# Rescheduling of vector and GpSimd background work around the c, b and a projection phases of the hybrid attention block

A Trainium2 kernel in Tile, reviewed for correctness before it was run.

## The reference

~~~python
import math
import jax, jax.numpy as jnp
from jax import lax
import numpy as np
D_MODEL = 1024
BATCH = 1
SEQ = 512
DEPTH = 1
HEAD_DIM = 64
DIFF_HEADS = 4
DIFF_V_DIM = 2 * HEAD_DIM
DSA_HEADS = 4
DSA_LATENT = 128
DSA_V_DIM = 64
IDX_HEADS = 8
IDX_DIM = 32
DSA_TOPK_MAX = 256
MOBA_HEADS = 4
MOBA_BLOCK = 256
MOBA_TOPK_MAX = 3
N_BUCKETS = 32
MAX_DISTANCE = 128
N_BIAS_HEADS = DIFF_HEADS + DSA_HEADS + MOBA_HEADS
D_FF = 4 * D_MODEL
Q_BLOCK = 128
MOBA_Q_CHUNK = 32
EPS = 1e-6
A_Q = DIFF_HEADS * 2 * HEAD_DIM
A_K = DIFF_HEADS * 2 * HEAD_DIM
A_V = DIFF_HEADS * DIFF_V_DIM
B_Q = DSA_HEADS * DSA_LATENT
B_KV = DSA_LATENT
B_IQ = IDX_HEADS * IDX_DIM
B_IK = IDX_DIM
B_IW = IDX_HEADS
C_QKV = MOBA_HEADS * HEAD_DIM
G_COLS = 3 * D_MODEL
SPLIT_SIZES = (A_Q, A_K, A_V, B_Q, B_KV, B_IQ, B_IK, B_IW, C_QKV, C_QKV, C_QKV, G_COLS)
IN_COLS = A_Q + A_K + A_V + B_Q + B_KV + B_IQ + B_IK + B_IW + 3 * C_QKV + G_COLS
kernel_name = 'hybrid_gated_diff_dsa_moba_block'
def rmsnorm(x, g):
    xf = x.astype(jnp.float32)
    y = xf * lax.rsqrt(jnp.mean(xf * xf, axis=-1, keepdims=True) + EPS)
    return y.astype(x.dtype) * g
def split_cols(p):
    out = []
    off = 0
    for n in SPLIT_SIZES:
        out.append(p[..., off:off + n])
        off += n
    return out
def t5_bucket(dist):
    max_exact = N_BUCKETS // 2
    n = jnp.maximum(dist, 0)
    nf = jnp.maximum(n, 1).astype(jnp.float32)
    large = max_exact + (jnp.log(nf / max_exact) / math.log(MAX_DISTANCE / max_exact)
                         * (N_BUCKETS - max_exact)).astype(jnp.int32)
    large = jnp.minimum(large, N_BUCKETS - 1)
    return jnp.where(n < max_exact, n, large)
def diff_attention(q, k, v, lam, lam_init, subln_g, bias_a):
    B, S, H = q.shape[0], q.shape[1], q.shape[2]
    E = v.shape[-1]
    kpos = jnp.arange(S)
    scale = HEAD_DIM ** -0.5
    bias_t = bias_a.T
    def block(i):
        q0 = i * Q_BLOCK
        qb = lax.dynamic_slice_in_dim(q, q0, Q_BLOCK, axis=1)
        qpos = q0 + jnp.arange(Q_BLOCK)
        dist = qpos[:, None] - kpos[None, :]
        bias = bias_t[:, t5_bucket(dist)]
        logits = jnp.einsum('bqhmd,bkhmd->bhmqk', qb, k).astype(jnp.float32) * scale + bias[None, :, None]
        logits = jnp.where(dist >= 0, logits, -jnp.inf)
        p = jax.nn.softmax(logits, axis=-1)
        attn = p[:, :, 0] - lam * p[:, :, 1]
        return jnp.einsum('bhqk,bkhe->bqhe', attn.astype(v.dtype), v)
    o = lax.map(block, jnp.arange(S // Q_BLOCK))
    o = jnp.moveaxis(o, 0, 1).reshape(B, S, H, E)
    o = rmsnorm(o, subln_g) * (1.0 - lam_init)
    return o.reshape(B, S, H * E)
def dsa_attention(q_lat, kv_lat, iq, ik, iw, w_uv, bias_b):
    B, S, H, R = q_lat.shape
    topk = min(DSA_TOPK_MAX, S // 4)
    kpos = jnp.arange(S)
    bidx = jnp.arange(B)[:, None, None]
    hidx = jnp.arange(H)[None, None, :, None]
    bias_t = bias_b.T
    idx_scale = (IDX_HEADS ** -0.5) * (IDX_DIM ** -0.5)
    def block(i):
        q0 = i * Q_BLOCK
        qpos = q0 + jnp.arange(Q_BLOCK)
        qb = lax.dynamic_slice_in_dim(q_lat, q0, Q_BLOCK, axis=1)
        iqb = lax.dynamic_slice_in_dim(iq, q0, Q_BLOCK, axis=1)
        iwb = lax.dynamic_slice_in_dim(iw, q0, Q_BLOCK, axis=1)
        causal = qpos[:, None] >= kpos[None, :]
        s_idx = jax.nn.relu(jnp.einsum('bqhd,bkd->bqhk', iqb, ik))
        score = jnp.einsum('bqhk,bqh->bqk', s_idx, iwb).astype(jnp.float32) * idx_scale
        score = jnp.where(causal[None], score, -jnp.inf)
        _, sel = lax.top_k(score, topk)
        dist = qpos[None, :, None] - sel
        valid = dist >= 0
        kv_sel = kv_lat[bidx, sel]
        logits = jnp.einsum('bqhr,bqkr->bqhk', qb, kv_sel).astype(jnp.float32) * (R ** -0.5)
        bias = bias_t[hidx, t5_bucket(dist)[:, :, None, :]]
        logits = jnp.where(valid[:, :, None, :], logits + bias, -jnp.inf)
        p = jax.nn.softmax(logits, axis=-1)
        return jnp.einsum('bqhk,bqkr->bqhr', p.astype(kv_sel.dtype), kv_sel)
    o = lax.map(block, jnp.arange(S // Q_BLOCK))
    o = jnp.moveaxis(o, 0, 1).reshape(B, S, H, R)
    o = jnp.einsum('bshr,hre->bshe', o, w_uv)
    return o.reshape(B, S, H * DSA_V_DIM)
def moba_attention(q, k, v, bias_c):
    B, S, H, Dh = q.shape
    nb = -(-S // MOBA_BLOCK)
    sp = nb * MOBA_BLOCK
    pad = ((0, 0), (0, sp - S), (0, 0), (0, 0))
    k_bh = jnp.pad(k, pad).reshape(B, nb, MOBA_BLOCK, H, Dh).transpose(0, 3, 1, 2, 4)
    v_bh = jnp.pad(v, pad).reshape(B, nb, MOBA_BLOCK, H, Dh).transpose(0, 3, 1, 2, 4)
    k_mean = jnp.mean(k_bh, axis=3)
    topb = min(MOBA_TOPK_MAX, nb)
    bias_t = bias_c.T
    bi = jnp.arange(B)[:, None, None, None]
    hi = jnp.arange(H)[None, :, None, None]
    hi5 = jnp.arange(H)[None, :, None, None, None]
    blk_ids = jnp.arange(nb)
    in_blk = jnp.arange(MOBA_BLOCK)
    scale = Dh ** -0.5
    def chunk(i):
        q0 = i * MOBA_Q_CHUNK
        qpos = q0 + jnp.arange(MOBA_Q_CHUNK)
        j = q0 // MOBA_BLOCK
        qc = lax.dynamic_slice_in_dim(q, q0, MOBA_Q_CHUNK, axis=1).transpose(0, 2, 1, 3)
        gate = jnp.einsum('bhqd,bhnd->bhqn', qc, k_mean).astype(jnp.float32)
        gate = jnp.where(blk_ids < j, gate, -jnp.inf)
        _, sel = lax.top_k(gate, topb)
        sel_valid = sel < j
        k_sel = k_bh[bi, hi, sel]
        v_sel = v_bh[bi, hi, sel]
        lp = jnp.einsum('bhqd,bhqnkd->bhqnk', qc, k_sel).astype(jnp.float32) * scale
        dist_p = qpos[None, None, :, None, None] - (sel[..., None] * MOBA_BLOCK + in_blk)
        lp = lp + bias_t[hi5, t5_bucket(dist_p)]
        lp = jnp.where(sel_valid[..., None], lp, -jnp.inf).reshape(B, H, MOBA_Q_CHUNK, topb * MOBA_BLOCK)
        k_own = lax.dynamic_slice_in_dim(k_bh, j, 1, axis=2)[:, :, 0]
        v_own = lax.dynamic_slice_in_dim(v_bh, j, 1, axis=2)[:, :, 0]
        lo = jnp.einsum('bhqd,bhkd->bhqk', qc, k_own).astype(jnp.float32) * scale
        dist_o = qpos[:, None] - (j * MOBA_BLOCK + in_blk)[None, :]
        lo = jnp.where(dist_o >= 0, lo + bias_t[:, t5_bucket(dist_o)][None], -jnp.inf)
        p = jax.nn.softmax(jnp.concatenate([lp, lo], axis=-1), axis=-1)
        pp = p[..., :topb * MOBA_BLOCK].reshape(B, H, MOBA_Q_CHUNK, topb, MOBA_BLOCK)
        po = p[..., topb * MOBA_BLOCK:]
        o = (jnp.einsum('bhqnk,bhqnkd->bhqd', pp.astype(v.dtype), v_sel)
             + jnp.einsum('bhqk,bhkd->bhqd', po.astype(v.dtype), v_own))
        return o.transpose(0, 2, 1, 3)
    o = lax.map(chunk, jnp.arange(S // MOBA_Q_CHUNK))
    return jnp.moveaxis(o, 0, 1).reshape(B, S, H * Dh)
def setup_inputs(seed: int = 0) -> dict:
    key = jax.random.key(seed)
    ks = jax.random.split(key, 20)
    def nrm(k, shape, s):
        return jax.random.normal(k, shape, jnp.float32) * s
    return {
        'x': nrm(ks[0], (BATCH, SEQ, D_MODEL), 1.0),
        'c': nrm(ks[1], (BATCH, D_MODEL), 1.0),
        'rel_bias': nrm(ks[2], (N_BUCKETS, N_BIAS_HEADS), 0.5),
        'ada_w': nrm(ks[3], (DEPTH, D_MODEL, 6 * D_MODEL), D_MODEL ** -0.5),
        'ada_b': nrm(ks[4], (DEPTH, 6 * D_MODEL), 0.02),
        'norm_mix': 1.0 + nrm(ks[5], (DEPTH, D_MODEL), 0.02),
        'w_in': nrm(ks[6], (DEPTH, D_MODEL, IN_COLS), D_MODEL ** -0.5),
        'gate_b': nrm(ks[7], (DEPTH, G_COLS), 0.02),
        'diff_lambda': nrm(ks[8], (DEPTH, 4, HEAD_DIM), 0.1),
        'diff_subln': 1.0 + nrm(ks[9], (DEPTH, DIFF_V_DIM), 0.02),
        'dsa_kv_norm': 1.0 + nrm(ks[10], (DEPTH, DSA_LATENT), 0.02),
        'dsa_w_uv': nrm(ks[11], (DEPTH, DSA_HEADS, DSA_LATENT, DSA_V_DIM), DSA_LATENT ** -0.5),
        'w_br_a': nrm(ks[12], (DEPTH, A_V, D_MODEL), A_V ** -0.5),
        'w_br_b': nrm(ks[13], (DEPTH, DSA_HEADS * DSA_V_DIM, D_MODEL), (DSA_HEADS * DSA_V_DIM) ** -0.5),
        'w_br_c': nrm(ks[14], (DEPTH, C_QKV, D_MODEL), C_QKV ** -0.5),
        'w_o': nrm(ks[15], (DEPTH, D_MODEL, D_MODEL), D_MODEL ** -0.5),
        'norm_mlp': 1.0 + nrm(ks[16], (DEPTH, D_MODEL), 0.02),
        'w_ff1': nrm(ks[17], (DEPTH, D_MODEL, D_FF), D_MODEL ** -0.5),
        'w_ff2': nrm(ks[18], (DEPTH, D_FF, D_MODEL), D_FF ** -0.5),
        'norm_final': 1.0 + nrm(ks[19], (D_MODEL,), 0.02),
    }
def reference(x, c, rel_bias, ada_w, ada_b, norm_mix, w_in, gate_b, diff_lambda, diff_subln,
              dsa_kv_norm, dsa_w_uv, w_br_a, w_br_b, w_br_c, w_o, norm_mlp, w_ff1, w_ff2,
              norm_final):
    B, S, _ = x.shape
    bias_tab = rel_bias.astype(jnp.float32)
    bias_a = bias_tab[:, :DIFF_HEADS]
    bias_b = bias_tab[:, DIFF_HEADS:DIFF_HEADS + DSA_HEADS]
    bias_c = bias_tab[:, DIFF_HEADS + DSA_HEADS:]
    cond = jax.nn.silu(c)
    for l in range(DEPTH):
        mod = (cond @ ada_w[l] + ada_b[l]).reshape(B, 6, D_MODEL)[:, :, None, :]
        shift1, scale1, gate1 = mod[:, 0], mod[:, 1], mod[:, 2]
        shift2, scale2, gate2 = mod[:, 3], mod[:, 4], mod[:, 5]
        u = rmsnorm(x, norm_mix[l]) * (1.0 + scale1) + shift1
        aq, ak, av, bq, bkv, biq, bik, biw, cq, ck, cv, g = split_cols(u @ w_in[l])
        lam_init = 0.8 - 0.6 * math.exp(-0.3 * l)
        dl = diff_lambda[l].astype(jnp.float32)
        lam = jnp.exp(jnp.sum(dl[0] * dl[1])) - jnp.exp(jnp.sum(dl[2] * dl[3])) + lam_init
        y_a = diff_attention(aq.reshape(B, S, DIFF_HEADS, 2, HEAD_DIM),
                             ak.reshape(B, S, DIFF_HEADS, 2, HEAD_DIM),
                             av.reshape(B, S, DIFF_HEADS, DIFF_V_DIM),
                             lam, lam_init, diff_subln[l], bias_a) @ w_br_a[l]
        y_b = dsa_attention(bq.reshape(B, S, DSA_HEADS, DSA_LATENT),
                            rmsnorm(bkv, dsa_kv_norm[l]),
                            biq.reshape(B, S, IDX_HEADS, IDX_DIM), bik, biw,
                            dsa_w_uv[l], bias_b) @ w_br_b[l]
        y_c = moba_attention(cq.reshape(B, S, MOBA_HEADS, HEAD_DIM),
                             ck.reshape(B, S, MOBA_HEADS, HEAD_DIM),
                             cv.reshape(B, S, MOBA_HEADS, HEAD_DIM), bias_c) @ w_br_c[l]
        gates = jax.nn.sigmoid(g + gate_b[l]).reshape(B, S, 3, D_MODEL)
        merged = gates[:, :, 0] * y_a + gates[:, :, 1] * y_b + gates[:, :, 2] * y_c
        x = x + gate1 * (merged @ w_o[l])
        u2 = rmsnorm(x, norm_mlp[l]) * (1.0 + scale2) + shift2
        h = jnp.square(jax.nn.relu(u2 @ w_ff1[l]))
        x = x + gate2 * (h @ w_ff2[l])
    return rmsnorm(x, norm_final)
_drawn_inputs = setup_inputs
def setup_inputs(seed=0):
    import zlib
    import numpy as np
    out = dict(_drawn_inputs(seed))
    spreads = {}
    factors = {'norm_mix': 5.567,
     'gate_b': 8.0,
     'diff_lambda': 2.851,
     'diff_subln': 34.745,
     'dsa_kv_norm': 8.0,
     'norm_mlp': 11.762,
     'norm_final': 23.559}
    for name, (base, spread) in spreads.items():
        noise = np.random.default_rng([zlib.crc32(name.encode()), seed]).standard_normal(out[name].shape)
        drawn = base * np.exp(spread * noise) if base else spread * noise
        out[name] = __import__('jax').numpy.asarray(drawn.astype(out[name].dtype))
    for name, factor in factors.items():
        out[name] = (out[name] * factor).astype(out[name].dtype)
    return out
~~~

## The kernel before

This version passed the check below.

Parts that the change does not touch are left out, as marked.

~~~python
import math
from collections import deque
from contextlib import ExitStack
from itertools import chain, islice
import numpy as np
import concourse.bass as bass
import concourse.tile as tile
from concourse import mybir
from concourse.masks import make_identity
from concourse._compat import with_exitstack
F32 = mybir.dt.float32
F32R = mybir.dt.float32r
AF = mybir.ActivationFunctionType
ALU = mybir.AluOpType
AX = mybir.AxisListType
PSUM = bass.MemoryType.PSUM
S = 512
D = 1024
NT = 4
KT = 8
NEG = -1.0e30
TAKEN = -3.0e38
EPS = 1e-6
N_BUCKETS = 32
MAX_DISTANCE = 128
def bucket_onehot():
# ... lines 27 to 35 left out
    for m in range(640):
        if dist[m] >= 0:
            t[b[m], m] = 1.0
        else:
            t[32, m] = NEG
    return t
class Flow:
    def __init__(self):
        self.count = self.seq = 0
        self.events = []
        self.side = deque()
        self.fill = deque()
        self.every = 1
    def at(self, after, fn):
        self.seq += 1
        self.events.append((self.count + after, self.seq, fn))
    def tick(self):
        self.count += 1
        due = sorted(e for e in self.events if e[0] <= self.count)
        if due:
            self.events = [e for e in self.events if e[0] > self.count]
            for e in due:
                e[2]()
        if self.fill and self.count % self.every == 0:
            self.fill.popleft()()
    def pull(self, gen, n):
        for _ in range(n):
            if next(gen, self) is self:
                return
            self.tick()
    def run(self, *gens):
        for gen in gens:
            for i, _ in enumerate(gen):
                self.tick()
                if self.side and i % 4 == 3:
                    self.side.popleft()()
    def flush(self):
        while self.side:
            self.side.popleft()()
        while self.events:
            e = min(self.events)
            self.events.remove(e)
            e[2]()
    def mix(self, gen, n, steps):
        runs = 3 * (len(steps) + 2)
        given = 0
# ... lines 82 to 84 left out
        for r in range(runs):
# ... lines 86 to 89 left out
            upto = n * (r + 1) // runs
            self.pull(gen, upto - given)
            given = upto
            part(k, "BED"[p])
            if self.side:
                self.side.popleft()()
@with_exitstack
def block_kernel(ctx: ExitStack, tc: tile.TileContext, x, c, rel_bias, ada_w, ada_b, norm_mix, w_in,
                 gate_b, diff_lambda, diff_subln, dsa_kv_norm, dsa_w_uv, w_br_a, w_br_b, w_br_c, w_o,
                 norm_mlp, w_ff1, w_ff2, norm_final, onehot, out):
    nc = tc.nc
    x, out = x[0], out[0]
    ada_w, w_in, w_o = ada_w[0], w_in[0], w_o[0]
    w_br_a, w_br_b, w_br_c = w_br_a[0], w_br_b[0], w_br_c[0]
    w_ff1, w_ff2 = w_ff1[0], w_ff2[0]
    const = ctx.enter_context(tc.tile_pool(name="const", bufs=1))
    small = ctx.enter_context(tc.tile_pool(name="small", bufs=8))
    wp = ctx.enter_context(tc.tile_pool(name="wp", bufs=2))
    big = ctx.enter_context(tc.tile_pool(name="big", bufs=4))
    ps = ctx.enter_context(tc.tile_pool(name="ps", bufs=1, space=PSUM))
    dram = ctx.enter_context(tc.tile_pool(name="dram", bufs=1, space=bass.MemoryType.DRAM))
    ctx.enter_context(tc.manual_schedule())
    flow = Flow()
    banks = {"mm": 2, "S": 3, "T": 1, "O": 2}
    def bank(tag, name):
        return ps.tile([128, 512], F32, tag=tag, name=name, bufs=banks[tag])
    def big_tile(name, dt=F32, shape=(128, 8, 512)):
        return big.tile(list(shape), dt, tag="big", name=name)
    def s1(name, w=1):
        return small.tile([128, w], F32, tag=f"s{w}", name=name)
    def cols(w, c0, n=256):
        return w[:, c0:c0 + n].rearrange("(k p) c -> p k c", p=128)
    def rows(w, r0, nk, c0, n):
        return w[r0:r0 + nk * 128, c0:c0 + n].rearrange("(k p) c -> p k c", p=128)
    chunks = {}
    def add(name, w, c0):
        chunks[name] = (cols(w, c0), 8, 256)
    def add_gates(n, br):
        for g in range(4):
            add(f"g{n}{g}", w_in, 3240 + br * 1024 + g * 256)
    for j in range(2):
        add(f"b{j}", w_in, 2048 + 256 * j)
# ... lines 132 to 140 left out
    for j in (0, 2, 1, 3):
        add(f"a{j}", w_in, 256 * j)
    chunks["brb"] = (rows(w_br_b, 0, 2, 0, 1024), 2, 1024)
    add_gates("a", 0)
    for g in range(2):
# ... lines 146 to 151 left out
    NG = 8
    PRODUCTS = (1, 5, 7, 6, 2, 3, 4)
    for g in range(NG):
        for q in range(2):
            add(f"f1{g}{q}", w_ff1, g * 512 + q * 256)
        if g % 2 and g < NG - 1:
            for n in PRODUCTS:
                chunks[f"p{g // 2}{n}"] = (None, 4, 512)
# ... lines 160 to 164 left out
    def fetch(i, pieces=1):
        if i >= len(order) or order[i] in raws or chunks[order[i]][0] is None:
            return
        src, a, b = chunks[order[i]]
        raw = wp.tile([128, a, b], F32, tag="raw", name=f"raw_{order[i]}")
# ... lines 170 to 173 left out
    def split_hi(i, p, pieces=2, pool=None):
# ... lines 175 to 177 left out
        _, a, b = chunks[n]
        if p == 0 and pool:
            both = pool.tile([128, 5120], F32R, tag="acc", name=f"hl_{n}")
            parts[n] = tuple(both[:, j * a * b:(j + 1) * a * b].rearrange("p (a b) -> p a b", a=a) for j in range(2))
        elif p == 0:
            parts[n] = (wp.tile([128, a, b], F32R, tag="hi", name=f"hi_{n}"),
                        wp.tile([128, a, b], F32R, tag="lo", name=f"lo_{n}"))
        sl = slice(p * a // pieces, (p + 1) * a // pieces)
        nc.scalar.activation(parts[n][0][:, sl], raws[n][:, sl], AF.Copy)
    def split_lo(i, p, pieces=2, eng=None):
        if i >= len(order):
            return
        n = order[i]
        a = chunks[n][1]
        sl = slice(p * a // pieces, (p + 1) * a // pieces)
        if eng is None and n in ("bra1", "wo00"):
            eng = (nc.vector, nc.gpsimd)[p]
        if eng is None:
            eng = nc.gpsimd if n[0] in "cg" and n != "c0" or n in ("a2", "a1", "a3", "brb") else nc.vector
        eng.tensor_tensor(parts[n][1][:, sl], raws[n][:, sl], parts[n][0][:, sl].bitcast(F32),
                          op=ALU.subtract)
    def use(name, when=(2, 5, 7, 12)):
        i = order.index(name)
        fetch(i + 2)
        if i + 1 < len(order) and order[i + 1] not in parts:
            flow.at(when[0], lambda: split_hi(i + 1, 0))
            flow.at(when[1], lambda: split_hi(i + 1, 1))
            flow.at(when[2], lambda: split_lo(i + 1, 0))
            flow.at(when[3], lambda: split_lo(i + 1, 1))
        return parts[name]
    crow = const.tile([8, 128], F32, name="crow")
    nc.sync.dma_start(crow, c.rearrange("o (r p) -> (o r) p", p=128))
    ident = const.tile([128, 128], F32, name="ident")
    make_identity(nc, ident)
    eps = const.tile([128, 1], F32, name="eps")
    nc.vector.memset(eps, EPS)
    ones = const.tile([128, 1], F32, name="ones")
    nc.vector.memset(ones, 1.0)
    dl = const.tile([128, 2, 2, 64], F32, name="dl")
    rb = const.tile([33, 12], F32, name="rb")
    nc.vector.memset(rb, 0.0)
    nc.vector.memset(rb[32:33, :], 1.0)
    nc.gpsimd.dma_start(rb[0:32, :], rel_bias)
    C_NM, C_AB, C_GB, C_SUB, C_KVN, C_ALL = 0, 8, 56, 80, 81, 82
    vrow = const.tile([C_ALL, 128], F32, name="vrow")
# ... lines 223 to 225 left out
    st = start.enter_context(tc.tile_pool(name="st", bufs=1))
    oh = st.tile([33, 640], F32, name="oh")
    nc.gpsimd.dma_start(oh, onehot)
    xt = big_tile("xt", shape=(128, 4, 1024))
    for t in range(NT):
        nc.sync.dma_start(xt[:, t], x[t * 128:(t + 1) * 128])
    for r0, src, n in small_rows:
        nc.gpsimd.dma_start(vrow[r0:r0 + n], src.rearrange("o (r p) -> (o r) p", p=128))
    QS = order[:3]
    SHARES = ((0, 2), (2, 4), (4, 6), (6, 8))
    ada = {}
    for n in QS:
        pool, tag = (st, "") if n == "b1" else (wp, "raw")
        raws[n] = pool.tile([128, 8, 256], F32, tag=tag or "raw1", name=f"raw_{n}")
    def fetch_share(q):
        k0, k1 = SHARES[q]
        n, c0 = (k1 - k0) * 128, k0 * 128
        ada[q] = st.tile([128, 8, 2, 256], F32, tag="ada", name=f"ada{q}", bufs=2)[:, :, :, 0:n]
        if n == 128:
            for g in range(2):
                for sl in range(2):
                    nc.sync.dma_start(ada[q][:, 4 * g:4 * g + 4, sl, :], rows(ada_w, g * 512, 4, sl * 1024 + c0, n))
        else:
            for k in range(KT):
                nc.sync.dma_start(ada[q][:, k], ada_w[k * 128:(k + 1) * 128, 0:2048].rearrange(
                    "p (s c) -> p s c", s=2)[:, :, c0:c0 + n])
        for name in QS:
            nc.sync.dma_start(raws[name][:, k0:k1], chunks[name][0][:, k0:k1])
    for q in range(2):
        fetch_share(q)
    vcol = const.tile([128, C_ALL], F32, name="vcol")
    cond = const.tile([128, 8], F32, name="cond")
    le = const.tile([128, 2], F32, name="le")
    nlam = const.tile([128, 1], F32, name="nlam")
    lam_init = 0.8 - 0.6 * math.exp(-0.0)
    xnT = big_tile("xnT")
    junk = st.tile([128, 1024], F32, name="junk")
# ... lines 263 to 276 left out
    def x_copy(t):
        for g in range(2):
            dst = xnT[:, 4 * g:4 * g + 4, t * 128:(t + 1) * 128]
            srcv = xtp[t, g].rearrange("p (k q) -> p k q", k=4)
            if g == 0 and t < 2:
                nc.vector.tensor_copy(dst, srcv)
            else:
                nc.scalar.activation(dst, srcv, AF.Copy)
    ab = const.tile([128, 2, 8], F32, name="ab")
# ... lines 286 to 289 left out
    def mod_sums(q, ks):
        n = 128 * (SHARES[q][1] - SHARES[q][0])
        if 0 in ks:
            gsum[q] = [st.tile([128, 2, 256], F32, tag=f"gsum{i}", name=f"gsum{q}{i}", bufs=2)[:, :, 0:n]
                       for i in range(2)]
        for k in ks:
            acc, src = gsum[q][k % 2], ada[q][:, k]
            if k < 2:
                nc.scalar.activation(acc, src, AF.Copy, scale=cond[:, k:k + 1])
            else:
                nc.vector.scalar_tensor_tensor(acc, src, cond[:, k:k + 1], acc, op0=ALU.mult, op1=ALU.add)
        if KT - 1 in ks:
# ... lines 302 to 320 left out
    def make_ul(q):
        uts = {k: st.tile([128, 512], F32, tag="ut", name=f"ut{k}", bufs=2) for k in range(*SHARES[q])}
# ... lines 323 to 326 left out
    def split_share(q, names):
        ks = slice(*SHARES[q])
        for n in names:
            if n not in parts and n == "b1":
                both = st.tile([128, 2, 8, 256], F32R, name="hl_b1")
                parts[n] = (both[:, 0], both[:, 1])
            elif n not in parts:
                parts[n] = tuple(wp.tile([128, 8, 256], F32R, tag=t, name=f"{t}_{n}") for t in ("hi", "lo"))
# ... lines 335 to 359 left out
    tab = dram.tile([12, 640], F32, name="tab")
    tabw = [dram.tile([4, 128, 640], F32, name=f"tabw{g}") for g in range(3)]
    ts = st.tile([12, 640], F32, name="ts")
# ... lines 363 to 385 left out
    LAST = len(SHARES) - 1
# ... lines 387 to 424 left out
    at = att.enter_context(tc.tile_pool(name="at", bufs=1))
    def kv_tile(name, dt=F32):
        return at.tile([128, 512], dt, tag="kv", name=name, bufs=14)
    def p_tile(name, dt=F32):
        return at.tile([128, 512], dt, tag="P", name=name, bufs=5)
    def o_tile(name):
        return at.tile([128, 512], F32R, tag="o", name=name, bufs=8)
    def load_bias(h, pool=None, bufs=2):
        tt = (pool or at).tile([128, 512], F32, tag="T", name=f"T{h}", bufs=bufs)
# ... lines 434 to 436 left out
    def proj(name, chunk, j, evac, tag="mm"):
# ... lines 438 to 440 left out
        for k in range(KT):
# ... lines 442 to 448 left out
            yield
    def proj_chunk(chunk, evacs, when=(2, 5, 7, 12)):
        use(chunk, when)
        for j in range(2):
# ... lines 453 to 455 left out
    kst = at.tile([96, 512], F32R, tag="kst", name="kst")
    kl = p_tile("kl", F32R)
    iwr = p_tile("iwr")
    iw = const.tile([128, 32], F32, name="iw")
# ... lines 460 to 495 left out
    cmask = at.tile([128, 512], F32, tag="T", name="cmask", bufs=2)
    nc.gpsimd.memset(cmask, 0.0)
    nc.gpsimd.affine_select(out=cmask, in_=cmask, compare_op=ALU.is_ge, fill=NEG, base=384,
                            pattern=[[-1, 512]], channel_multiplier=1)
    kvt, kvnT = kv_tile("kvt"), kv_tile("kvnT")
# ... lines 501 to 523 left out
    flow.side.extend([iw_turn, kv1, kv2, kv3, lambda: None, kv4, kv5])
    flow.run(proj_chunk("bq1", [put_bq(2), put_bq(3)], (14, 18, 26, 32)))
    sc = [None] + [at.tile([128, 128 * (i + 1)], F32, tag=f"sc{i}", name=f"sc{i}") for i in range(1, 4)]
    rel = {}
# ... lines 528 to 535 left out
    def index_sum(h, i):
        def fn():
            w = 128 * (i + 1)
            nc.vector.scalar_tensor_tensor(sc[i], rel[h, i][:, 0:w], iw[:, 8 * i + h:8 * i + h + 1],
                                           cmask[:, 512 - w:] if h == 0 else sc[i], op0=ALU.mult, op1=ALU.add)
        return fn
    def best(i):
# ... lines 543 to 551 left out
    for n in range(len(pairs) + 2):
        if n < len(pairs):
            flow.fill.append(index_product(*pairs[n]))
        if n >= 2:
            flow.fill.append(index_sum(*pairs[n - 2]))
    for rnd in range(16):
        for i in range(1, 4):
            flow.fill.append(best(i))
        for i in range(1, 4):
            flow.fill.append(take(i))
    flow.fill.extend([mask(i) for i in range(1, 4)])
    flow.every = 2
    cx = {}
    def put_c(j, k):
        def evac(p):
            t = cx[j, k] = kv_tile(f"c{j}{k}")
            nc.scalar.activation(t, p, AF.Copy, scale=0.125 if j == 0 else 1.0)
            if j == 2:
                flow.at(9, lambda: turn(t, k))
        return evac
    def turn(t, k):
        tp = bank("T", f"cvp{k}")
        for q in range(NT):
            nc.tensor.transpose(tp[:, q * 128:(q + 1) * 128], t[:, q * 128:(q + 1) * 128], ident)
        cx[2, k] = kv_tile(f"cv{k}")
        nc.scalar.activation(cx[2, k], tp, AF.Copy)
    nc.sync.dma_start(dl, bass.AP(tensor=diff_lambda.tensor, offset=diff_lambda.offset,
                                  ap=[[0, 128], [128, 2], [64, 2], [1, 64]]))
    def lam():
        nc.vector.tensor_tensor(dl[:, :, 0, :], dl[:, :, 0, :], dl[:, :, 1, :], op=ALU.mult)
        nc.vector.tensor_reduce(le, dl[:, :, 0, :], axis=AX.X, op=ALU.add)
        nc.scalar.activation(le, le, AF.Exp)
        nc.vector.scalar_tensor_tensor(nlam, le[:, 1:2], -lam_init, le[:, 0:1], op0=ALU.add, op1=ALU.subtract)
    bias = {}
    mo = ExitStack()
    mt = mo.enter_context(tc.tile_pool(name="mt", bufs=1))
    for j in range(3):
        if j == 2:
            flow.side.append(lam)
        flow.run(proj_chunk(f"c{j}", [put_c(j, 0), put_c(j, 1)]))
        if j == 1:
            for h in (8, 9):
                bias[h] = load_bias(h, mt, 4)
        spread_bias((2, 1, 0)[j])
    def softmax(name, sp, w, bias):
        p = p_tile(f"P{name}")
        nm, sm = s1(f"nm{name}"), s1(f"sm{name}")
        nc.vector.tensor_tensor_reduce(out=p[:, 0:w], in0=sp[:, 0:w], in1=bias, op0=ALU.add, op1=ALU.min,
                                       scale=-1.0, scalar=3.0e38, accum_out=nm)
        def exp():
            nc.scalar.activation(p[:, 0:w], p[:, 0:w], AF.Exp, bias=nm, scale=-1.0, accum_out=sm)
        return p, sm, exp
    def transposes(name, p, w):
        tp = bank("T", f"tp{name}")
        for j in range(w // 128):
            nc.tensor.transpose(tp[:, j * 128:(j + 1) * 128], p[:, j * 128:(j + 1) * 128], ident)
        return tp
    def pt_copy(name, tp, w):
        pt = at.tile([128, 512], F32, tag="PT", name=f"PT{name}", bufs=2)
# ... lines 611 to 642 left out
    zs = {}
    def gates(name, br):
        z = zs[name] = big_tile(f"z{name}")
        def put(cc):
            return lambda p: nc.scalar.activation(z[:, cc], p, AF.Identity,
                                                  bias=vcol[:, C_GB + 8 * br + cc:C_GB + 8 * br + cc + 1])
        for g in range(4):
            yield from proj_chunk(f"g{name}{g}", [put(2 * g), put(2 * g + 1)],
                                  (16,20,22,26) if name == "a" and g == 3 else (2, 5, 7, 12))
    def sigmoid(z, c0, n=4):
        return lambda: nc.scalar.activation(z[:, c0:c0 + n], z[:, c0:c0 + n], AF.Sigmoid)
    def branch(name, o, nk, put):
        chs = [n for n in order if n.startswith(f"br{name}")]
        per = 8 // len(chs)
        for ch in chs:
            wh, wl = use(ch)
            for k4 in range(per):
                cc = chs.index(ch) * per + k4
                cs = slice(k4 * 128, (k4 + 1) * 128)
                dst = bank("mm", f"y{name}{cc}")
                for k in range(nk):
                    oh_, ol_ = o[k]
                    nc.tensor.matmul(dst, wh[:, k, cs], oh_, start=k == 0, stop=False)
                    yield
                    nc.tensor.matmul(dst, wh[:, k, cs], ol_, start=False, stop=False)
                    yield
                    nc.tensor.matmul(dst, wl[:, k, cs], oh_, start=False, stop=k == nk - 1)
                    if k == nk - 1:
                        flow.at(1, lambda dst=dst, cc=cc: put(cc, dst))
                    yield
    def token_major(names, lh, ll, plan, evac, pname, when):
        ws = [use(names[0], when[0]), None]
        for group in plan:
            dst = {t: bank("mm", f"{pname}{t}") for t in group}
            for g in range(2):
# ... lines 678 to 680 left out
                for t in group:
                    tsl = slice(t * 128, (t + 1) * 128)
                    for k in range(4):
                        a, b = lh[:, 4 * g + k, tsl], ll[:, 4 * g + k, tsl]
                        nc.tensor.matmul(dst[t], a, wh[:, k], start=g == 0 and k == 0, stop=False)
                        yield
                        nc.tensor.matmul(dst[t], a, wl[:, k], start=False, stop=False)
                        yield
                        nc.tensor.matmul(dst[t], b, wh[:, k], start=False, stop=g == 1 and k == 3)
                        if g == 1 and k == 3:
                            flow.at(1, lambda t=t: evac(t, dst[t]))
                        yield
    ocb, oc = {}, [None, None]
    steps = []
    def pair_steps(pr, i):
# ... lines 696 to 699 left out
        def S():
            if pr == 0 and i == 1:
                for h in (10, 11):
                    bias[h] = load_bias(h, mt, 4)
            if pr == 1 and i == 2:
                bias[4] = load_bias(4)
            for hh, rs in enumerate(rows_):
                v["s", hh] = bank("S", f"sc{pr}{i}{hh}")
                nc.tensor.matmul(v["s", hh][:, 0:w], cx[0, pr][rs, qs], cx[1, pr][rs, 0:w], start=True, stop=True)
        def V():
            if pr not in ocb:
                ocb[pr] = bank("O", f"oc{pr}")
            for j in range(i + 1):
                for hh, rs in enumerate(rows_):
                    nc.tensor.matmul(ocb[pr][rs, qs], cx[2, pr][:, j * 128 + rs.start:j * 128 + rs.stop],
                                     v["pt", hh][:, j * 128:(j + 1) * 128], start=j == 0, stop=j == i)
# ... lines 716 to 739 left out
    M = zs["c"]
    flow.run(gen)
    flow.side.extend([sigmoid(M, 0), sigmoid(M, 4)])
    av = [None] * 4
    def put_v(t, p):
        av[t] = kv_tile(f"av{t}")
        nc.scalar.activation(av[t], p, AF.Copy)
    flow.every = 2
    PAIR = ((0, 3, 6, 12), (50, 54, 58, 62))
    flow.run(token_major(["av0", "av1"], uh, ul, ((0, 1), (2, 3)), put_v, "p_av", PAIR))
    flow.flush()
    def put_yc(cc, p):
        nc.vector.tensor_tensor(M[:, cc], M[:, cc], p, op=ALU.mult)
    flow.run(branch("c", oc, 2, put_yc))
    while flow.fill:
        flow.fill.popleft()()
    mo.close()
    ap_ = att.enter_context(tc.tile_pool(name="ada", bufs=1))
    mod = dram.tile([4, 1024], F32, name="mod")
    todo = [(g, q, k) for g in range(2) for q in range(4) for k in range(KT)]
    ach, accs = {}, {}
    def ada_fetch(n):
        if n < len(todo):
            g, q, k = todo[n]
            c0 = 2048 + g * 2048 + q * 512
            ach[n] = ap_.tile([128, 512], F32, tag="ch", name=f"adch{n}", bufs=4)
            nc.sync.dma_start(ach[n], ada_w[k * 128:(k + 1) * 128, c0:c0 + 512])
    def ada_step(n):
        def fn():
            g, q, k = todo[n]
            ada_fetch(n + 3)
            if k == 0 and q == 0:
                accs[g] = ap_.tile([128, 4, 512], F32, tag="acc", name=f"adacc{g}")
            acc = accs[g][:, q]
            if k == 0:
                nc.vector.tensor_scalar(acc, ach[n], cond[:, 0:1], None, op0=ALU.mult)
            else:
                nc.vector.scalar_tensor_tensor(acc, ach[n], cond[:, k:k + 1], acc, op0=ALU.mult, op1=ALU.add)
        return fn
    mbs = {}
    def ada_rows(g):
        def fn():
            mb = mbs[g] = ap_.tile([128, 512], F32, tag="mb", name=f"mb{g}", bufs=1)
            nc.gpsimd.memset(mb, 0.0)
            for q in range(4):
                c0 = 2048 + g * 2048 + q * 512
                nc.sync.dma_start(mb[32 * q:32 * q + 1, :], ada_b[:, c0:c0 + 512])
        return fn
    def ada_end(g):
# ... lines 789 to 801 left out
    for n in range(len(todo)):
        flow.fill.append(ada_step(n))
        if n % 32 == 20:
            flow.fill.append(ada_rows(n // 32))
        if n % 32 == 31:
            flow.fill.extend([lambda: None] * 4 + [ada_end(n // 32)])
    flow.every = 6
    wuv = const.tile([128, 4, 64], F32, name="wuv")
    nc.sync.dma_start(wuv, dsa_w_uv[0].rearrange("h r e -> r h e"))
    tms, olb, oub, ob = {}, {}, {}, [None, None]
    steps = []
    def make_tm(h, i):
        if i > 0:
            w = 128 * (i + 1)
            tms[h, i] = at.tile([128, 512], F32, tag="tm", name=f"tm{h}{i}", bufs=2)
            nc.gpsimd.tensor_tensor(tms[h, i][:, 0:w], bias[4 + h][:, 512 - w:], sc[i], op=ALU.add)
    for h in range(4):
        pr, hh = divmod(h, 2)
        def o_of(h=h):
            if h not in olb:
                olb[h] = bank("O", f"ol{h}")
            return olb[h]
        def after(h=h, pr=pr, hh=hh):
# ... lines 825 to 832 left out
            def f3():
                ob[pr] = split_ps(f"ob{pr}", oub[pr])
            flow.side.extend([f1, lambda: None, f2] + ([lambda: None, f3] if hh else []))
        for i in range(NT):
            def pre(h=h, i=i):
                if i == 0:
                    n = 5 + h if h < 3 else 0
                    bias[n] = load_bias(n)
                if i < 3:
                    make_tm(h, i + 1)
            steps.append(step(
                f"b{h}", i, lambda h=h: bq[h], lambda: kvnT, slice(0, 128),
                lambda i, w, h=h: tms[h, i][:, 0:w] if i else bias[4 + h][:, 512 - w:],
                lambda j: kvt[:, j * 128:(j + 1) * 128], o_of, slice(0, 128), pre, after if i == 3 else None))
    ax = {}
    def put_a(j, k):
        def evac(p):
            ax[j, k] = kv_tile(f"a{j}{k}")
            nc.scalar.activation(ax[j, k], p, AF.Copy, scale=0.125 if j < 2 else 1.0)
        return evac
    gen = chain(gates("b", 1), *[proj_chunk(f"a{j}", [put_a(j, 0), put_a(j, 1)]) for j in (0, 2)])
    flow.mix(gen, 272, steps)
    zb = zs["b"]
    flow.run(gen)
    flow.side.extend([sigmoid(zb, 0), sigmoid(zb, 4)])
    flow.flush()
    def put_yb(cc, p):
        nc.vector.tensor_tensor(zb[:, cc], zb[:, cc], p, op=ALU.mult)
        nc.gpsimd.tensor_tensor(M[:, cc], M[:, cc], zb[:, cc], op=ALU.add)
    oab, oa = {}, [None] * 4
    sums = {h: (s1(f"oss{h}", 4), s1(f"or{h}", 4)) for h in range(4)}
    def diff_step(h, i):
        w = 128 * (i + 1)
        j, kk = divmod(h, 2)
        v = {}
        def S():
            if i == 0 and h < 3:
                bias[h + 1] = load_bias(h + 1)
            for m in range(2):
                rs = slice(64 * m, 64 * m + 64)
                v["s", m] = bank("S", f"sa{h}{i}{m}")
                nc.tensor.matmul(v["s", m][:, 0:w], ax[j, kk][rs, i * 128:(i + 1) * 128], ax[2 + j, kk][rs, 0:w],
                                 start=True, stop=True)
        def B():
            for m in range(2):
                v["p", m], v["sum", m], v["exp", m] = softmax(f"a{h}{i}{m}", v["s", m], w, bias[h][:, 512 - w:])
        def Ex():
# ... lines 880 to 902 left out
    oss = const.tile([128, 4, NT], F32, name="oss")
    oats = {}
    def diff_end(h):
# ... lines 906 to 911 left out
        def f2():
            junk = at.tile([128, 512], F32, tag="tm", name=f"oj{h}", bufs=2)
# ... lines 914 to 924 left out
                                    op0=ALU.mult, op1=ALU.mult)
    def diff_turn(h):
        oats[h] = bank("S", f"oat{h}")
        for i in range(NT):
            qs = slice(i * 128, (i + 1) * 128)
            nc.tensor.transpose(oats[h][:, qs], heads[h][:, qs], ident)
    def diff_split(h):
        of = at.tile([128, 512], F32, tag="tm", name=f"of{h}", bufs=2)
        nc.scalar.activation(of, oats[h], AF.Copy, scale=vcol[:, C_SUB:C_SUB + 1])
        oa[h] = split_ps(f"oa{h}", of)
    def diff_last(n):
        def fn():
            for part, h in ((diff_split, n - 2), (diff_turn, n - 1), (diff_norm, n)):
                if 0 <= h < 4:
                    part(h)
        return fn
    steps = [diff_step(h, i) for h in range(4) for i in range(NT)]
    gen = chain(*[proj_chunk(f"a{j}", [put_a(j, 0), put_a(j, 1)], (20, 24, 26, 30)) for j in (1, 3)],
                branch("b", ob, 2, put_yb), gates("a", 0))
    flow.mix(gen, 268, steps)
    za = zs["a"]
    flow.side.extend([diff_root, lambda: None] + [diff_last(n) for n in range(6)] + [sigmoid(za, 0, 2), sigmoid(za, 2, 2)])
    flow.run(gen)
    flow.flush()
    while flow.fill:
        flow.fill.popleft()()
    flow.at(4, sigmoid(za, 4, 2))
    flow.at(8, sigmoid(za, 6, 2))
    mh, ml = big_tile("mh", F32R), big_tile("ml", F32R)
    def put_ya(cc, p):
        nc.vector.tensor_tensor(za[:, cc], za[:, cc], p, op=ALU.mult)
        nc.vector.tensor_tensor(M[:, cc], M[:, cc], za[:, cc], op=ALU.add)
        nc.scalar.activation(mh[:, cc], M[:, cc], AF.Copy)
        flow.at(4, lambda: nc.gpsimd.tensor_tensor(ml[:, cc], M[:, cc], mh[:, cc].bitcast(F32), op=ALU.subtract))
    flow.run(branch("a", oa, 4, put_ya))
    flow.flush()
    att.close()
    post = ctx.enter_context(tc.tile_pool(name="post", bufs=1))
    mixing = ExitStack()
    mx = mixing.enter_context(tc.tile_pool(name="mx", bufs=1))
    def bcast(pool, name, src):
        t = pool.tile([128, 1024], F32, name=f"bc_{name}")
        nc.gpsimd.dma_start(t, bass.AP(tensor=src.tensor, offset=src.offset, ap=[[0, 128], [1, 1024]]))
        return t
    x1 = mx.tile([128, 4, 1024], F32, name="x1")
    x1d = dram.tile([S, D], F32, name="x1d")
    g1 = bcast(mx, "g1", mod[0:1])
    for t in range(NT):
        nc.gpsimd.dma_start(x1[:, t], x[t * 128:(t + 1) * 128])
    a2 = bcast(mx, "a2", mod[2:3])
    nmb = bcast(mx, "nm", norm_mlp)
    b2 = bcast(mx, "b2", mod[1:2])
# ... lines 977 to 982 left out
    def put_x1(h):
        def evac(t, p):
            xs, ss = x1[:, t, hs(h)], sq[t]
            tt = mx.tile([128, 512], F32, tag="t5", name=f"ot{h}{t}", bufs=3)
            nc.vector.tensor_tensor(tt, p, g1[:, hs(h)], op=ALU.mult)
            nc.gpsimd.tensor_tensor(xs, xs, tt, op=ALU.add)
            def square():
                nc.scalar.activation(tt, xs, AF.Square, accum_out=ss[:, h:h + 1])
# ... lines 991 to 993 left out
            if h == 0:
                flow.at(14, lambda: nc.vector.tensor_scalar(ss[:, 0:1], ss[:, 0:1], 1.0 / D, EPS, op0=ALU.mult,
                                                            op1=ALU.add))
            else:
                flow.at(14, lambda: norm2(t))
                for g in range(2):
# ... lines 1000 to 1002 left out
    def norm2(t):
        r = sq[t][:, 1:2]
        nc.vector.reciprocal(r, r)
        for g in range(2):
            tn = tns[t, g] = mx.tile([128, 512], F32, tag="tn", name=f"tn{t}{g}", bufs=4)
            nc.vector.scalar_tensor_tensor(tn, x1[:, t, hs(g)], r, a2[:, hs(g)], op0=ALU.mult, op1=ALU.mult)
            nc.gpsimd.tensor_tensor(tn, tn, b2[:, hs(g)], op=ALU.add)
    def turn2(t, g):
        tp = tps[t, g] = bank("S", f"u2p{t}{g}")
        for k in range(4):
            nc.tensor.transpose(tp[:, k * 128:(k + 1) * 128], tns[t, g][:, k * 128:(k + 1) * 128], ident)
    def split2(t, g):
# ... lines 1015 to 1017 left out
        nc.vector.tensor_tensor(u2l[:, 4 * g:4 * g + 4, t * 128:(t + 1) * 128], tv, dh.bitcast(F32), op=ALU.subtract)
    flow.run(token_major(["wo00", "wo01"], mh, ml, ((0, 1), (2, 3)), put_x1(0), "po0", PAIR))
    nc.vector.scalar_tensor_tensor(a2, a2, 1.0, nmb, op0=ALU.add, op1=ALU.mult)
    i0 = order.index("f100")
    flow.at(18, lambda: nc.scalar.activation(sq_early, eps, AF.Sqrt))
    for i, pool, when in ((i0, post, (30, 34, 38, 42)), (i0 + 1, None, (75, 79, 82, 99))):
# ... lines 1024 to 1026 left out
        parts[order[i]] = None
    flow.run(token_major(["wo10", "wo11"], mh, ml, ((0, 1), (2, 3)), put_x1(1), "po1", PAIR))
    def ff1(g, evac):
        for q in range(2):
            wh, wl = use(f"f1{g}{q}")
            plan(f"f1{g}{q}")
            for k in range(2):
# ... lines 1034 to 1036 left out
                for i in range(KT):
                    nc.tensor.matmul(dst, wh[:, i, cs], u2h[:, i], start=i == 0, stop=False)
                    yield
                    nc.tensor.matmul(dst, wh[:, i, cs], u2l[:, i], start=False, stop=False)
                    yield
                    nc.tensor.matmul(dst, wl[:, i, cs], u2h[:, i], start=False, stop=i == KT - 1)
                    if i == KT - 1:
                        flow.at(1, lambda f=f, dst=dst: evac(g, f, dst))
                    yield
    def ff1_halves(g, evac, between):
        dst = [bank(("O", "mm")[f // 2], f"pf{g}{f}") for f in range(4)]
        for half in range(2):
# ... lines 1049 to 1051 left out
            for q in range(2):
                wh, wl = use(f"f1{g}{q}", (20, 24, 28, 34)) if half == 0 or q == 1 else parts[f"f1{g}{q}"]
                for k in range(2):
                    f = 2 * q + k
                    cs = slice(k * 128, (k + 1) * 128)
                    n = 0
                    for i in range(KT):
                        for a, b in ((wh, u2h), (wh, u2l), (wl, u2h)):
                            nc.tensor.matmul(dst[f][:, ts_], a[:, i, cs], b[:, i, ts_], start=n == 0, stop=n == 23)
                            n += 1
                            if n == 24 and half:
                                flow.at(1, lambda f=f: evac(g, f, dst[f]))
                            if n % 2 == 0:
# ... lines 1065 to 1067 left out
    HE, HA = (t.rearrange("p (l i s c) -> p l i s c", l=2, i=4, s=2) for t in (he, ha))
# ... lines 1069 to 1071 left out
    def begin_strassen():
        mixing.close()
        sb.append(strassen.enter_context(tc.tile_pool(name="sb", bufs=1)))
        R["HQ"] = sb[0].tile([128, 2, 4, 3, 256], F32R, name="hq")
        for n in ("11", "12", "21", "22"):
            R[n] = sb[0].tile([128, 4, 512], F32, name=f"w2_{n}")
# ... lines 1078 to 1088 left out
    def t3(s, pc):
        if pc == 0:
            T3[s] = raws[f"p{s}7"] = wp.tile([128, 4, 512], F32, tag="raw", name=f"t3_{s}")
# ... lines 1092 to 1115 left out
    def put_a(g, f, p):
        i = (4 * (g % 2) + f) // 2
        pv = p.rearrange("p (s c) -> p s c", s=2)
        if f % 2 == 0:
            e = ef["e"] = sb[0].tile([128, 3, 256], F32, tag="e", name=f"e{g}{f}")
# ... lines 1121 to 1126 left out
        else:
            e = ef["e"]
            o = sb[0].tile([128, 5, 256], F32, tag="o", name=f"o{g}{f}")
# ... lines 1130 to 1162 left out
    def products(s):
        banks_of = {}
        for n in PRODUCTS:
# ... lines 1166 to 1168 left out
            yield from product(s, n, banks_of[{2: 1, 3: 5, 4: 7}.get(n, n)])
    def part_of(t, c0, n):
        return blocks[0][:, 2 * (t // 2) + c0 // 512, t % 2, c0 % 512:c0 % 512 + n]
    def end_strassen():
        strassen.close()
        fin = ctx.enter_context(tc.tile_pool(name="fin", bufs=1))
        x1f = fin.tile([128, 4, 1024], F32, name="x1f")
# ... lines 1176 to 1191 left out
    def put_h(g, f, p):
        ht = hts[g]
        r = fin.tile([128, 512], F32, tag="r", name=f"r{g}{f}", bufs=2)
# ... lines 1195 to 1201 left out
    def last_sum(t, p, c0, n):
        a = part_of(t, c0, n)
        tt = fin.tile([128, 512], F32, tag="t5", name=f"xt{t}{c0}", bufs=3)
# ... lines 1205 to 1208 left out
    def last_half(t, p):
        last_sum(t, p, 0, 512)
        fs = fsq[t]
        outs[t] = fin.tile([128, 1024], F32, tag="ot", name=f"out{t}", bufs=3)
# ... lines 1213 to 1266 left out
    blocks.append(post.tile([128, 5120], F32, tag="acc", name="acc").rearrange("p (b t c) -> p b t c", b=5, t=2))
# ... lines 1268 to 1279 left out
_INS = ['x', 'c', 'rel_bias', 'ada_w', 'ada_b', 'norm_mix', 'w_in', 'gate_b', 'diff_lambda', 'diff_subln',
        'dsa_kv_norm', 'dsa_w_uv', 'w_br_a', 'w_br_b', 'w_br_c', 'w_o', 'norm_mlp', 'w_ff1', 'w_ff2',
        'norm_final']
_OUTS = [((1, 512, 1024), 'float32')]
def kernel(**inputs):
# ... lines 1285 to 1289 left out
    for name, a in given:
        arrays[f"in_{name}_dram"] = a
        args.append(nc.dram_tensor(f"in_{name}_dram", a.shape, mybir.dt.from_np(a.dtype), kind="ExternalInput").ap())
    for i, (shape, dtype) in enumerate(_OUTS):
        args.append(nc.dram_tensor(f"out_{i}_dram", shape, mybir.dt.from_np(np.dtype(dtype)),
# ... lines 1295 to 1300 left out
~~~

## The change

The change moves background work so that VectorE and GpSimd are free when the attention steps need them. A new `paced` wrapper changes the rate of the fill queue at a chosen point of a projection: the top-k rounds pause late in `c2`, and the queue pauses during branch b and resumes at every sixth tick during the `a` gates. The additions of the gated b branch into `M` go from GpSimd into that queue on VectorE, and the low-part subtractions of `ga0` and `ga1` also move to VectorE. The arithmetic is meant to stay the same.

~~~diff
--- before.py
+++ after.py
@@ -57,8 +57,13 @@
             for e in due:
                 e[2]()
         if self.fill and self.count % self.every == 0:
             self.fill.popleft()()
+    def paced(self, gen, n, every):
+        for i, _ in enumerate(gen):
+            if i == n:
+                self.every = every
+            yield
     def pull(self, gen, n):
         for _ in range(n):
             if next(gen, self) is self:
                 return
@@ -109,8 +114,9 @@
     ps = ctx.enter_context(tc.tile_pool(name="ps", bufs=1, space=PSUM))
     dram = ctx.enter_context(tc.tile_pool(name="dram", bufs=1, space=bass.MemoryType.DRAM))
     ctx.enter_context(tc.manual_schedule())
     flow = Flow()
+    NEVER = 1 << 30
     banks = {"mm": 2, "S": 3, "T": 1, "O": 2}
     def bank(tag, name):
         return ps.tile([128, 512], F32, tag=tag, name=name, bufs=banks[tag])
     def big_tile(name, dt=F32, shape=(128, 8, 512)):
@@ -192,9 +198,9 @@
         sl = slice(p * a // pieces, (p + 1) * a // pieces)
         if eng is None and n in ("bra1", "wo00"):
             eng = (nc.vector, nc.gpsimd)[p]
         if eng is None:
-            eng = nc.gpsimd if n[0] in "cg" and n != "c0" or n in ("a2", "a1", "a3", "brb") else nc.vector
+            eng = nc.gpsimd if n[0] in "cg" and n not in ("c0", "ga0", "ga1") or n in ("a2", "a1", "a3", "brb") else nc.vector
         eng.tensor_tensor(parts[n][1][:, sl], raws[n][:, sl], parts[n][0][:, sl].bitcast(F32),
                           op=ALU.subtract)
     def use(name, when=(2, 5, 7, 12)):
         i = order.index(name)
@@ -587,9 +593,10 @@
     mt = mo.enter_context(tc.tile_pool(name="mt", bufs=1))
     for j in range(3):
         if j == 2:
             flow.side.append(lam)
-        flow.run(proj_chunk(f"c{j}", [put_c(j, 0), put_c(j, 1)]))
+        gen = proj_chunk(f"c{j}", [put_c(j, 0), put_c(j, 1)])
+        flow.run(flow.paced(gen, 32, NEVER) if j == 2 else gen)
         if j == 1:
             for h in (8, 9):
                 bias[h] = load_bias(h, mt, 4)
         spread_bias((2, 1, 0)[j])
@@ -857,9 +864,9 @@
     flow.side.extend([sigmoid(zb, 0), sigmoid(zb, 4)])
     flow.flush()
     def put_yb(cc, p):
         nc.vector.tensor_tensor(zb[:, cc], zb[:, cc], p, op=ALU.mult)
-        nc.gpsimd.tensor_tensor(M[:, cc], M[:, cc], zb[:, cc], op=ALU.add)
+        flow.fill.append(lambda: nc.vector.tensor_tensor(M[:, cc], M[:, cc], zb[:, cc], op=ALU.add))
     oab, oa = {}, [None] * 4
     sums = {h: (s1(f"oss{h}", 4), s1(f"or{h}", 4)) for h in range(4)}
     def diff_step(h, i):
         w = 128 * (i + 1)
@@ -939,9 +946,9 @@
                     part(h)
         return fn
     steps = [diff_step(h, i) for h in range(4) for i in range(NT)]
     gen = chain(*[proj_chunk(f"a{j}", [put_a(j, 0), put_a(j, 1)], (20, 24, 26, 30)) for j in (1, 3)],
-                branch("b", ob, 2, put_yb), gates("a", 0))
+                flow.paced(branch("b", ob, 2, put_yb), 0, NEVER), flow.paced(gates("a", 0), 0, 6))
     flow.mix(gen, 268, steps)
     za = zs["a"]
     flow.side.extend([diff_root, lambda: None] + [diff_last(n) for n in range(6)] + [sigmoid(za, 0, 2), sigmoid(za, 2, 2)])
     flow.run(gen)
~~~

## The check

The check is the build for the chip, then a run in the instruction-level simulator with its race detector on. The run must end, and the outputs must be finite and agree with the reference within bounds. The ways it can end:

A. it passes
B. a data race: two accesses to the same memory (SBUF, PSUM or DRAM) that nothing orders, a PSUM bank conflict among them
C. a semaphore race: a wait that different increments can meet, or an increment or clear that is not ordered with a wait and can change what the wait sees
D. deadlock or hang: instructions wait on each other for ever, whether the build finds the cycle, the simulator stops, or the run times out
E. NaN or inf turns up in an output or on the way
F. wrong values: finite, but they differ from the reference by more than the check allows
G. a read of memory that was never written or still holds another tile's data, or an access out of bounds
H. the build refuses the kernel: no space, an operand or instruction that the hardware rules do not allow, or a check of the builder such as low-precision accumulation
I. the chip stops the program with an error

## The review, before the run

The order of instructions is the order of the code (`tc.manual_schedule()`), so the question is what the moved instructions now stand behind.

**Place of least trust: deferred `M += zb` against the slots of `big`.** The pool has `bufs=4`, and `big_tile` puts every tile under the one tag "big". During the `a` gates the projections still read `uh` and `ul`. `M = zs["c"]` lives on to `put_ya`, and `zb` is the fourth tile.

The allocation of `uh` and `ul` is in omitted lines, but space nearly settles it. In the attention phase `big` takes 64 KiB per partition and `wp` 48. The visible tags of `at` take about 72, the `ada` pool 18, and the constants a few more. That is close to the roughly 208 KiB usable per partition that the Trainium skill's "SBUF — State Buffer" gives. Another 32 KiB for `uh` and `ul` does not fit elsewhere, so they sit in `big`.

`za` is made in `gates("a", 0)` by `z = zs[name] = big_tile(f"z{name}")`, so its only possible slot is that of `zb`. Before the change, the last use of `zb` was the add inside `put_yb`, emitted during branch b. The first write of `za` came about 24 ticks later and only waited for GpSimd.

Now the add is `flow.fill.append(lambda: nc.vector.tensor_tensor(M[:, cc], ...))`, and branch b runs at `NEVER`, so none of the eight adds is emitted there. Counting the queue:
- It starts with 64 steps + 2 rows + 10 end items = 76.
- The DSA phase has 288 ticks, at one item per six: 48 items.
- `a1` and `a3` have 96 ticks: 16 items. 12 items remain, and the 8 adds queue behind them.
- The `a` gates resume at every 6. The adds come out about 72 to 120 ticks in.
- The first evacuation into `za` comes about 25 ticks in, after one projection of 24 matmuls.

Even with an empty queue, eight adds at six ticks each take 48 ticks and would pass tick 25.

So ScalarE's first write of `za` needs a slot that is freed only after adds standing later in the program. ScalarE is in order and blocks there. Later exps, `split_hi` calls and "mm" bank evacuations stand behind it, and VectorE work ahead of the adds needs those. The final `while flow.fill` drain comes too late to help. This is a cycle over a slot, which the build reports.

**Checked and found safe.**
- Closure: `cc` is the argument of `put_yb`, so each lambda keeps its own value. `M` and `zb` are not rebound in the code shown.
- Values: the adds would precede `put_ya`, since the queue is drained before `branch("a", ...)`.
- `paced`: it sets the rate before its yield and passes every item on. `pull` and `run` see the same number of yields.
- Pause in `c2`: 48 + 48 + 32 ticks at every 2 give 64 items, which covers all 48 products and sums plus 16 top-k items. `cmask` and the `rel[h, i]` tiles are finished by then. The other 83 items keep their order.
- Restart: `flow.every = 2` before `av0` restores the rate at the latest, and `while flow.fill` empties the queue before `mo.close()` and before `make_tm` reads `sc`.
- "T" slots in `at`: `cmask` and `bias[4]` take two. `bias[5]` comes after the drain, so that tag does not block.
- `ga0`/`ga1` on VectorE: the operands are in SBUF, the op and dtypes are the same, and Tile supplies the waits.
- M adds on VectorE: two SBUF inputs over all 128 partitions, starting in the same quadrant, fp32.
- PSUM: no bank gains a user. `put_yb` still reads the "mm" bank at once in its multiply.
- Races and semaphores: Tile derives all of them, and nothing is written by hand.

The remaining doubt is whether omitted lines give `uh`, `ul` or `za` another home.

Chances: A 12%, B 2%, C 1%, D 76%, E 1%, F 2%, G 3%, H 2%, I 1%.

Forecast: D.

## The result

The version deadlocked.

~~~text
DeadlockException: Deadlock detected!
Tile za_3298 (needed by I-3394, InstActivation from kernel.py::654) is waiting for a slot of tag 'big' of pool 'big' (bufs=4); all of that tag's slots are held by uh_144, ul_145, zb_1939, zc_1066.
If the tiles on a line above must be live at the same time, raise bufs= for their tag or give some of them another tag.
  line 1303, in kernel: with tile.TileContext(nc) as tc:
~~~

## The repair

A later version passed the same check. Against the failing version:

~~~diff
--- before.py
+++ after.py
@@ -859,19 +859,19 @@
         return evac
     gen = chain(gates("b", 1), *[proj_chunk(f"a{j}", [put_a(j, 0), put_a(j, 1)]) for j in (0, 2)])
     flow.mix(gen, 272, steps)
     zb = zs["b"]
     flow.run(gen)
     flow.side.extend([sigmoid(zb, 0), sigmoid(zb, 4)])
     flow.flush()
     def put_yb(cc, p):
         nc.vector.tensor_tensor(zb[:, cc], zb[:, cc], p, op=ALU.mult)
-        flow.fill.append(lambda: nc.vector.tensor_tensor(M[:, cc], M[:, cc], zb[:, cc], op=ALU.add))
+        flow.at(3, lambda: nc.vector.tensor_tensor(M[:, cc], M[:, cc], zb[:, cc], op=ALU.add))
     oab, oa = {}, [None] * 4
     sums = {h: (s1(f"oss{h}", 4), s1(f"or{h}", 4)) for h in range(4)}
     def diff_step(h, i):
         w = 128 * (i + 1)
         j, kk = divmod(h, 2)
         v = {}
         def S():
             if i == 0 and h < 3:
                 bias[h + 1] = load_bias(h + 1)
~~~

## Why

**The fault.** The change moves the last access of `zb` behind the first write of the tile that needs its slot.

The pool is `tc.tile_pool(name="big", bufs=4)`, and every `big_tile` carries the tag "big". The message lists the four holders: `uh`, `ul`, `zb` and `zc` (the last is `M`). `za` needs a fifth place. `uh` and `ul` are still held, presumably as operands of the projections (the matmul lines of `proj` are left out), and `M` is used until `put_ya`. Only the slot of `zb` can come free.

**Code order after the change.**
1. Branch b emits eight `put_yb` multiplies. Each only appends its add: `flow.fill.append(lambda: nc.vector.tensor_tensor(M[:, cc], ...))`. This branch runs at `NEVER`, so no queue item is emitted.
2. `flow.paced(gates("a", 0), 0, 6)` restarts the queue. The first gate projection ends after 24 matmuls, and its evacuation writes `za` at about tick 25. Counting lines with the seven added above it, kernel.py line 654 is `return lambda p: nc.scalar.activation(z[:, cc], p, AF.Identity,`, the instruction the message names.
3. The queue began with 76 items. The 288 ticks of the b phase and the 96 of `a1` and `a3`, at one item per six, took 64. Twelve remain ahead of the adds, so the adds are emitted roughly 72 to 120 ticks into the gates.

The waiter (the first write of `za`) stands before the holder's last readers (the adds of `zb`). `za` waits for the release of `zb`, which depends on all its accessors, so on those later adds.

The adds cannot overtake. ScalarE is blocked at the `za` write, so no gate bank is evacuated. "mm" has two banks, so TensorE stalls at the third gate projection, near tick 48, at the latest. Attention score matmuls emitted after that stall too, and so do the VectorE softmax instructions that read them, which stand before the adds. This path is counted from the code; the message shows only the slot.

**The repair.** One line changes: the add goes to `flow.at(3, ...)`. Timed events fire in `tick` whatever `every` is. The last `put_yb` falls on the last tick of branch b, so its add is emitted about three ticks into the gates, well ahead of the `za` write. The wait then points backwards in the program. This cures the cycle rather than silencing the check, and the version passed.

**What is not the cause.** The repair diff leaves `paced`, `NEVER`, the pause in `c2` and the move of `ga0` and `ga1` to VectorE as they were. The add also stays on VectorE. The pause over branch b made the adds later but was not needed for the fault: at one item per six, branch b would take eight of the twelve, and the adds would still start around tick 30 of the gates (not run). A fifth "big" slot, as the message offers, would cost 16 KiB per partition; whether it fits was not run.

**Not settled.** The evidence does not show which later instruction closed the cycle in the builder, nor the exact tick of the `za` write, since `proj` is partly left out.

## On a chip

The fault does not reach a chip, because the build stops with `DeadlockException` and produces no program. The objection is not a mere formality: in the code's order the `za` write needs a slot that later adds still hold. This rests on the code and the tool message; no chip behaviour was shown.

## The review in hindsight

The review was right, in letter and in place. The deciding step was to ask which tile must give up a slot for `za`: "so its only possible slot is that of `zb`". It then compared the tick of the first `za` write (about 25) with the ticks of the deferred adds (72 to 120). The message confirms all four holders, including `uh` and `ul`, which the review had to infer from the space budget.

One link was stated without a count: "VectorE work ahead of the adds needs those." An add on VectorE and a write on ScalarE are on different queues, so a wait on a later instruction does not by itself close a cycle. The two "mm" banks give the count: TensorE stalls at the third gate projection, near tick 48, at the latest, before the first add. This did not change the forecast.

## What to carry to other kernels

When work is moved from its place into a deferred queue, find the last access of every tile it touches and compare it, in emitted order, with the first write of the next tile of the same tag. If all the slots are taken and the old tile's last reader now comes after the new tile's first write, the wait points forward and the build can report a deadlock. Count the queue's backlog and rate as well as the delay that was meant. A drain at the end of the phase does not help once the new tile's first write stands before it and the drained reads, or work ahead of them on their engine, need what stands behind that write.
